# A change to a kernel

A Trainium2 kernel in raw Bass. Each change is traced through the code before it is run; then its result is given, and at the end why.

## The inputs

From the reference program:

~~~python
D_MODEL = 1024
BATCH = 1
SEQ = 256
DEPTH = 1
RET_HEADS = 4
RET_DK = 128
RET_DV = 256
RET_CHUNK = 128
ROPE_BASE = 10000.0
MOBA_HEADS = 8
MOBA_DH = 64
MOBA_BLOCK = 256
MOBA_TOPK = 3
MOBA_QBLOCK = 64
FFN_HIDDEN = ((8 * D_MODEL + 3 * 256 - 1) // (3 * 256)) * 256
RET_QK = RET_HEADS * RET_DK
RET_V = RET_HEADS * RET_DV
MOBA_W = MOBA_HEADS * MOBA_DH
IN_SPLITS = (RET_QK, RET_QK, RET_V, RET_V, MOBA_W, MOBA_W, MOBA_W, D_MODEL, D_MODEL)
IN_COLS = sum(IN_SPLITS)
RMS_EPS = 1e-6
GN_EPS = 1e-5
NEG = -1e30
DEPTH_2 = 2
N_A = DEPTH_2 // 2
N_B = DEPTH_2 - N_A
PLE_DIM = 256
FOX_HEADS = 16
FOX_HEAD_DIM = D_MODEL // FOX_HEADS
FOX_IN = 3 * D_MODEL + FOX_HEADS
FOX_GATE_BIAS = 3.0
MLA_HEADS = 16
QK_NOPE_DIM = 128
QK_ROPE_DIM = 64
V_HEAD_DIM = 128
Q_LORA_RANK = 384
KV_LORA_RANK = 256
ROPE_THETA = 10000.0
D_FF = 2816
BLOCK_Q = 128
LN_EPS = 1e-5
ALPHA = (2 * DEPTH_2) ** 0.25
BETA = (8 * DEPTH_2) ** -0.25
_drawn_inputs = setup_inputs
def setup_inputs(seed=0):
    out = dict(first_inputs(seed))
    for name, value in second_inputs(seed + 1).items():
        if name != "x":
            out[name + "_2"] = value
    return out
def setup_inputs(seed=0):
    import zlib
    import numpy as np
    out = dict(_drawn_inputs(seed))
    spreads = {}
    factors = {'norm1_w': 3.536,
     'q_norm_w': 8.0,
     'k_norm_w': 8.0,
     'norm2_w': 4.273,
     'ple_b_gate_2': 8.0,
     'fox_b_f_2': 44.36,
     'mla_q_norm_2': 8.0,
     'kv_norm_2': 8.0}
    for name, (base, spread) in spreads.items():
        noise = np.random.default_rng([zlib.crc32(name.encode()), seed]).standard_normal(out[name].shape)
        drawn = base * np.exp(spread * noise) if base else spread * noise
        out[name] = __import__('jax').numpy.asarray(drawn.astype(out[name].dtype))
    for name, factor in factors.items():
        out[name] = (out[name] * factor).astype(out[name].dtype)
    return out
~~~

## The kernel

This version passes the check below. Parts that the changes do not touch are left out, as marked.

~~~python
from contextlib import ExitStack
import math
import numpy as np
import concourse.bass as bass
from concourse import mybir
P = 128
T = 2
S = T * P
D = 1024
KD = D // P
CH = 512
RING = 3
UNIT = 2048
F_HID = 2816
HB = 256
FI = F_HID // HB
RET_H, RET_DK, RET_DV = 4, 128, 256
MOBA_H, MOBA_DH = 8, 64
FOX_H, FOX_DH = 16, 64
FOX_LO = 64
FOX_K = FOX_LO + FOX_H
MLA_H, NOPE, ROPE_D, VD = 16, 128, 64, 128
QL, KVL = 384, 256
PLE = 256
# ... lines 25 to 32 stand in the diff
ALU = mybir.AluOpType
ACT = mybir.ActivationFunctionType
AX_X = mybir.AxisListType.X
def shape_constants():
    c = {}
    c["ident"] = np.eye(P, dtype=np.float32)
    i = np.arange(P)
    c["mask"] = np.where(i[None, :] <= i[:, None], 0.0, NEG)
    lg = np.log1p(-np.exp2(-5.0 - np.arange(RET_H)))
    dec = np.zeros((P, RET_H, 3, P))
    for h in range(RET_H):
        diff = i[None, :] - i[:, None]
        own = np.where(diff >= 0, np.exp(np.maximum(diff, 0) * lg[h]), 0.0)
        dec[:, h, 0] = own
        dec[:, h, 1] = np.exp((diff + P) * lg[h])
        dec[:, h, 2] = own
    c["decay"] = (dec * RET_DK ** -0.5).reshape(P, RET_H * 3 * P)
    pos = np.arange(S).reshape(T, P).T
    def rope(half, base):
        inv = (base ** (-np.arange(half, dtype=np.float32) / np.float32(half))).astype(np.float32)
        ang = (pos[:, :, None].astype(np.float32) * inv).astype(np.float32)
        return np.cos(ang.astype(np.float64)), np.sin(ang.astype(np.float64))
    for name, half in (("rope_ret", RET_DK // 2), ("rope_mla", ROPE_D // 2)):
        cos, sin = rope(half, np.float32(10000.0))
        c[name] = np.concatenate([cos, cos, -sin, sin], 2).reshape(P, T * 4 * half)
    sel = np.zeros((FOX_K, FOX_H, P))
# ... lines 59 to 61 left out
    return {n: np.ascontiguousarray(a, dtype=np.float32) for n, a in c.items()}
def weight_units(w):
    units, at = [], {}
    def add(stage, kt, n, halves):
        at.setdefault(stage, []).append(len(units))
        units.append((stage, kt, n, halves))
# ... lines 68 to 75 left out
    def chunks(stage, m, k, c0, count, n=CH, per=4, first=0):
# ... lines 77 to 79 left out
    def ffn(f):
        for _ in range(3 * FI):
            add(f"ffn{f}", 0, 0, None)
# ... lines 83 to 91 left out
    ffn(0)
    ffn(1)
# ... lines 94 to 106 left out
    ffn(2)
    dense("ple_p0", w["ple_w_proj"][0], 0, 2, 0, D)
    chunks("ple_g0", w["ple_w_gate"][0], KD, 0, 2)
    chunks("kv_down", w["kv_w_down"], KD, 0, 1, n=KVL + ROPE_D)
    ffn(3)
    def kv_up(c):
        dense("kv_up", w["kv_w_up"], 0, 2, c * D, D)
    def uq(g):
        dense("uq", w["mla_w_uq"], 0, 3, g * QL, QL)
    for c in range(2):
        kv_up(c)
    chunks("dq", w["mla_w_dq"], KD, 0, 1, n=QL)
    kv_up(2)
    uq(0)
    kv_up(3)
    for g in range(1, 8):
        uq(g)
    for k0 in (0, 4):
        dense("mla_oa0", w["mla_w_o"], k0, 4, 0, CH)
    for k0 in (0, 4):
        dense("mla_oa1", w["mla_w_o"], k0, 4, CH, CH)
    for c in range(2):
        for k0 in (8, 12):
            dense(f"mla_ob{c}", w["mla_w_o"], k0, 4, c * CH, CH)
    ffn(4)
    dense("ple_p1", w["ple_w_proj"][1], 0, 2, 0, D)
    chunks("ple_g1", w["ple_w_gate"][1], KD, 0, 2)
    return units, at
def build(nc, dram, marks):
# ... lines 136 to 145 stand in the diff
            m = dram[f"ffn{n}_w_in"][l]
            ffn_w.append((m[:, 0:F_HID], m[:, F_HID:2 * F_HID], dram[f"ffn{n}_w_out"][l]))
    with ExitStack() as ctx:
        def sb(name, cols, dt=F32):
            return ctx.enter_context(nc.sbuf_tensor(name, [P, cols], dt))
        sems = {}
        def sem(name):
            sems[name] = ctx.enter_context(nc.semaphore(name))
            return sems[name]
        w_raw = [sb(f"w_raw{s}", UNIT) for s in range(RING)]
        w_hi = [sb(f"w_hi{s}", UNIT, F32R) for s in range(RING)]
        w_lo = [sb(f"w_lo{s}", UNIT, F32R) for s in range(RING)]
        x = sb("x", T * D)[:, :].rearrange("p (t n) -> p t n", t=T)
        xTh = sb("xTh", 16 * S, F32R)[:, :].rearrange("p (k n) -> p k n", k=16)
        fsel = xTh[0:FOX_K, 8:16, :].rearrange("p k (a n) -> p (k a) n", n=P)
        xTl = sb("xTl", 16 * S, F32R)[:, :].rearrange("p (k n) -> p k n", k=16)
        cqTh, cqTl = xTh[:, 13:16], xTl[:, 13:16]
        cTh = sb("cTh", 3 * S, F32R)[:, :].rearrange("p (k n) -> p k n", k=3)
        cTl = sb("cTl", 3 * S, F32R)[:, :].rearrange("p (k n) -> p k n", k=3)
        hTh = sb("hTh", 2 * S, F32R)[:, :].rearrange("p (k n) -> p k n", k=2)
        hTl = sb("hTl", 2 * S, F32R)[:, :].rearrange("p (k n) -> p k n", k=2)
        hLh, hLl = xTh[:, 8:10], xTl[:, 8:10]
        hid = sb("hid", 2 * S)[:, :].rearrange("p (k n) -> p k n", k=2)
        norm_c = hid.rearrange("p k n -> p (k n)")[:, 0:QL]
        tanh = sb("tanh", T * CH)[:, :].rearrange("p (t n) -> p t n", t=T)
        gb = sb("gb", 2 * D)[:, :].rearrange("p (a n) -> p a n", a=2)
# ... lines 172 to 193 left out
        class Carve:
            def __init__(self):
                self.at = 0
            def __call__(self, cols):
                self.at += cols
                assert self.at <= ARENA, self.at
                return arena[:, self.at - cols:self.at]
# ... lines 201 to 252 left out
        w_hi_done, w_used = sem("w_hi_done"), sem("w_used")
        w_lo_done = [sem(f"w_lo_done{s}") for s in range(RING)]
# ... lines 255 to 296 left out
        def _(sp):
# ... lines 298 to 300 left out
            def load(u):
                _, kt, n, halves = units[u]
                slot = w_raw[u % RING][:, 0:kt * n].rearrange("p (k n) -> p k n", k=kt)
                if u >= RING:
                    sp.wait_ge(w_lo_done[u % RING], u // RING)
                for (k0, k1), (n0, n1), src in halves:
                    sp.dma_start(slot[:, k0:k1, n0:n1], src).then_inc(w_loaded[u % RING], 16)
            def load_ffn(f):
                u0 = unit_at[f"ffn{f}"][0]
                gate, up, down = ffn_w[f]
                def columns(m, u_slot, need_lo, i):
                    if need_lo is not None:
                        sp.wait_ge(w_lo_done[u_slot], need_lo)
                    slot = w_raw[u_slot][:, :].rearrange("p (k n) -> p k n", k=KD)
                    src = m.rearrange("(k p) n -> p k n", p=P)
                    for k in (0, KD // 2):
                        sp.dma_start(slot[:, k:k + KD // 2], src[:, k:k + KD // 2, bass.ds(i * HB, HB)])\
                            .then_inc(w_loaded[u_slot], 16)
                def down_rows(u_slot, need_lo, i):
                    sp.wait_ge(w_lo_done[u_slot], need_lo)
                    slot = w_raw[u_slot][:, :].rearrange("p (k n) -> p k n", k=2)
                    for k in range(2):
                        sp.dma_start(slot[:, k], down[bass.ds(i * HB + k * P, P), :]).then_inc(w_loaded[u_slot], 16)
# ... lines 324 to 326 left out
                    columns(gate, (u0 + 2) % RING, i + (u0 - 1) // RING, i)
                    columns(up, u0 % RING, i + u0 // RING, i)
                    down_rows((u0 + 1) % RING, i + (u0 + 1) // RING, i - 1)
                u = u0 + 3 * FI - 1
                down_rows(u % RING, u // RING, FI - 1)
            for t in range(T):
                sp.dma_start(x[:, t], dram["x"][t * P:(t + 1) * P, :]).then_inc(x_loaded[t], 16)
            u = 0
            while u < N_UNITS:
                if units[u][3] is None:
                    load_ffn(int(units[u][0][3:]))
                    u += 3 * FI
                else:
                    load(u)
                    u += 1
                if u == 2:
                    for name, dst in CONSTS:
                        sp.dma_start(dst, const_src[name]).then_inc(const_loaded, 16)
            for t in range(T):
                need("sp", "norm", 9, t, 1)
                store_x(t)
            sp.wait_ge(out_stored, 16 * T)
        norm_src = [(dram["norm1_w"], None), (dram["norm2_w"], None)] + \
                   [(dram["ln_g"][l, j], dram["ln_b"][l, j]) for l in range(2) for j in range(4)]
        @block.gpsimd
        def _(pool):
# ... lines 353 to 364 stand in the diff
            return {"ret": ("gated", q, t), "moba": ("o", "moba", MOBA_H - 1), "mix": ("ev", f"moba_out{q}", t),
                    "fox": ("o", "fox", 8 * q + 7), "raw": ("ffn_out", 0, t)}.get(site, ("norm", site, t, q))
        O_BANK = [2, 3, 2, 3, 2, 1, 0, 1]
        def q_bank(g):
            return 0 if g else 4
        FOX_FILL = {0: ("fox_q1", 0), 2: ("fox_k1", 1), 3: ("fox_q2", 2), 4: ("fox_k2", 3), 8: ("fox_q3", 2),
                    9: ("fox_k3", 3)}
        @block.tensor
        def _(pe):
            ENG["pe"] = pe
            freed = {b: None for b in range(8)}
            def take(b, label):
                if freed[b]:
                    need("pe", *freed[b])
                freed[b] = label
            def transposes(b, free, label, pairs):
                take(b, free)
                for c, src in pairs:
                    mm = pe.matmul(bank[b][:, c:c + P], src, ident, is_transpose=True, start=True, stop=True)
                mm.then_inc(pe_done, mark("pe_done", *label))
            def mm3(out, ah, al, bh, bl, first, last):
                pe.matmul(out, ah, bh, start=first, stop=False)
                pe.matmul(out, ah, bl, start=False, stop=False)
                return pe.matmul(out, al, bh, start=False, stop=last)
            class Chunk:
                def __init__(self, stage, banks, src=None, slot0=0, half=None, ready=None):
                    self.us = unit_at[stage] if half is None else [unit_at[stage][half[0]]]
# ... lines 392 to 394 left out
                    self.kts = [units[u][1] for u in self.us]
                def run(self, *which, tiles=range(T)):
                    last = len(self.us) - 1
                    for t in tiles:
                        if which[0] == 0:
                            take(self.banks[t], ("ev", *self.name, t))
                        for w in which:
                            u, kt = self.us[w], self.kts[w]
                            n = units[u][2]
                            if t == 0:
                                pe.wait_ge(w_lo_done[u % RING], u // RING + 1)
                            wh, wl = (m[u % RING][:, 0:kt * n].rearrange("p (k n) -> p k n", k=kt)
                                      for m in (w_hi, w_lo))
                            c0 = 0 if self.half is None else self.half[1] * CH
                            cols = slice(c0, c0 + min(n, CH))
                            for j in range(kt):
# ... lines 411 to 414 left out
                                mm = mm3(bank[self.banks[t]][:, 0:cols.stop - cols.start], self.ah[:, a, tok],
                                         self.al[:, a, tok], wh[:, j, cols], wl[:, j, cols],
# ... lines 417 to 446 left out
            def ffn(f, site, src=None, mid=None):
                u0 = unit_at[f"ffn{f}"][0]
                g0 = f * FI
                assert 3 * FI == len(unit_at[f"ffn{f}"])
                def wide(slot, split, b):
                    pe.wait_ge(w_lo_done[slot], split)
                    wh, wl = (w[slot][:, :].rearrange("p (k m n) -> p k m n", k=KD, m=2) for w in (w_hi, w_lo))
# ... lines 454 to 458 left out
                def first(b, t):
                    u = u0 + b
                    if t == 0:
                        pe.wait_ge(w_lo_done[u % RING], u // RING + 1)
                    wh, wl = (w[u % RING][:, :].rearrange("p (k n) -> p k n", k=KD) for w in (w_hi, w_lo))
# ... lines 464 to 474 left out
                def down(slot, split, hh, hl, first, last, tiles=range(T)):
                    if tiles[0] == 0:
                        pe.wait_ge(w_lo_done[slot], split)
                    wh, wl = (w[slot][:, :].rearrange("p (k n) -> p k n", k=2) for w in (w_hi, w_lo))
                    for t in tiles:
                        tok = slice(t * P, (t + 1) * P)
                        for n in range(2):
                            cols = slice(n * CH, (n + 1) * CH)
                            for k in range(2):
                                mm = mm3(acc[:, t, cols], hh[:, k, tok], hl[:, k, tok], wh[:, k, cols],
                                         wl[:, k, cols], first and k == 0, last and k == 1)
# ... lines 486 to 524 left out
            def attention(name, heads, qk, v, dv, fill):
                def scores(h):
                    take(4 + h % 2, ("exp", name, h))
                    b = bank[4 + h % 2]
                    for t in range(T):
# ... lines 530 to 532 left out
                        *more, (q, k, _) = qk(h, t)
# ... lines 534 to 550 left out
                for s in range(heads + 2):
# ... lines 552 to 557 left out
                    for work in fill.get(s, ()):
# ... lines 559 to 570 left out
            rq = tile_steps("rq0", (0, 1), ready=0)
# ... lines 572 to 578 left out
            for h, stage in enumerate(("mq0", "mk0", "mv0", "rg0", "rg1")):
# ... lines 580 to 620 left out
            moba_out1 = Chunk("moba_out1", (2, 3))
            w_o0 = Chunk("w_o0", (0, 1), slot0=8, ready="mix")
            moba_out1.run(0, tiles=(0,))
            to_xT("mix", sga, (0,), b0=4)
            moba_out1.run(0, tiles=(1,))
# ... lines 626 to 630 left out
            ffn(0, 1, normed)
            for l in range(2):
# ... lines 633 to 641 left out
                ffn(1 + 2 * l, ("raw", 5)[l], (x, None)[l], turn_ckv if l else None)
                def kv(c):
                    u = unit_at["kv_up"][c]
                    pe.wait_ge(w_lo_done[u % RING], u // RING + 1)
                    wh, wl = (w[u % RING][:, :].rearrange("p (k h a n) -> p k h a n", k=2, h=4, a=2)
                              for w in (w_hi, w_lo))
# ... lines 648 to 665 left out
                if l == 0:
                    v4 = tile_steps("fox_v4", (2, 3), ready=2)
# ... lines 668 to 670 left out
                if l == 0:
                    v4[1]()
                    v4[2]()
                    u = unit_at["fox_f"][0]
                    take(4, ("fz",))
                    pe.wait_ge(w_lo_done[u % RING], u // RING + 1)
                    wh, wl = (w[u % RING][:, 0:KD * FOX_H].rearrange("p (k n) -> p k n", k=KD) for w in (w_hi, w_lo))
# ... lines 678 to 683 left out
                    def turned(stage, b):
                        u = unit_at[stage][0]
                        take(b, ("fT", stage))
                        pe.wait_ge(w_lo_done[u % RING], u // RING + 1)
                        wh, wl = (w[u % RING][:, :].rearrange("p (k m n) -> p k m n", k=KD, m=2) for w in (w_hi, w_lo))
# ... lines 689 to 709 left out
                    v5 = unit_steps("fox_v5", (0, 1))
                    o0, o1 = (unit_steps(f"fox_o{c}", b) for c, b in ((0, (0, 1)), (1, (2, 3))))
                    fill = {s: [lambda a=a: turned(*a)] for s, a in FOX_FILL.items()}
                    fill |= {5: [v5[0]], 6: [v5[1]], 11: [lambda: to_xT("fox", fo, (0,), b0=2)],
                             15: [lambda: need_xT("fox", (0,)), o0[0]], 16: [o1[0]]}
                    attention("fox", FOX_H, fox_qk, fox_v, FOX_DH, fill)
# ... lines 716 to 722 left out
                else:
# ... lines 724 to 735 left out
                    def uq(g):
                        u = unit_at["uq"][g]
                        pe.wait_ge(w_lo_done[u % RING], u // RING + 1)
                        wh, wl = (w[u % RING][:, 0:3 * QL].rearrange("p (k n) -> p k n", k=3) for w in (w_hi, w_lo))
# ... lines 740 to 764 left out
                    uq(0)
                    kv(3)
                    turn_q(0)
                    uq(1)
# ... lines 769 to 772 left out
                    fill = {s: [] for s in range(MLA_H + 2)}
                    for g in range(7):
                        fill[2 * g + 4].append(lambda g=g: turn_o(g))
                    for g in range(1, 8):
                        fill[2 * g - 2].append(lambda g=g: turn_q(g))
                    for g in range(2, 8):
                        fill[2 * g - 3].append(lambda g=g: uq(g))
                    oa = [unit_steps(f"mla_oa{c}", (2, 3)) for c in range(2)]
                    fill[13] += [lambda: [need("pe", "oT", g) for g in range(4)], oa[0][0]]
                    fill[15].append(oa[0][1])
                    fill[16].append(oa[1][0])
                    fill[17].append(oa[1][1])
                    attention("mla", MLA_H, mla_qk, lambda h, t: vv[:, t, h * VD:(h + 1) * VD], VD, fill)
# ... lines 786 to 798 left out
                ffn(2 + 2 * l, 3 + 4 * l, x)
# ... lines 800 to 811 left out
                if l == 0:
                    kv_down = tile_steps("kv_down0", (4, 5), ready=5)
# ... lines 814 to 817 left out
        def _(act):
            ENG["act"] = act
            split = [0]
            def split_to(n):
                while split[0] < min(n, N_UNITS):
                    u = split[0]
                    cols = units[u][1] * units[u][2] or UNIT
                    act.wait_ge(w_loaded[u % RING], 32 * (u // RING + 1))
                    if u >= RING:
                        act.wait_ge(w_used, u - RING + 1)
                    nc.scalar.activation(w_hi[u % RING][:, 0:cols], w_raw[u % RING][:, 0:cols], ACT.Copy)\
                        .then_inc(w_hi_done, 1)
                    split[0] += 1
            def ahead(stage, part=None):
                us = unit_at[stage]
                split_to((us[-1] if part is None else us[part]) + RING)
# ... lines 834 to 863 left out
            def norm_and_turn(site, rms=False, first=None, early=None, between=None, b0=0):
# ... lines 865 to 868 left out
                if early is not None:
                    split_to(early)
# ... lines 871 to 880 left out
            def ffn(f, mid=None):
                u0 = unit_at[f"ffn{f}"][0]
                g0 = f * FI
                def split_unit(slot, loaded, used):
                    act.wait_ge(w_loaded[slot], loaded)
                    act.wait_ge(w_used, used)
                    nc.scalar.activation(w_hi[slot][:, :], w_raw[slot][:, :], ACT.Copy).then_inc(w_hi_done, 1)
# ... lines 888 to 907 left out
                split_to(u0 + 3)
                half_tanh(0, u0 + 1)
                split_to(u0 + 4)
# ... lines 911 to 920 left out
                split_to(u0 + 3 * FI + 1)
            def attention(name, heads, scale, fill):
# ... lines 923 to 933 left out
                for s in range(heads + 3):
                    for work in fill.get(s - 1, ()):
# ... lines 936 to 948 left out
            norm_and_turn(0, rms=True, early=1, between=lambda: split_to(2), b0=4)
            split_to(3)
# ... lines 951 to 956 left out
            ahead("rq0")
            ahead("rk0")
            for n, stage in enumerate(("rv0", "rv1")):
# ... lines 960 to 966 left out
            for n, stage in enumerate(("mq0", "mk0")):
# ... lines 968 to 988 left out
            ahead("rg0", 0)
            keep_ro(2)
            gate("rg0", (2, 3), lambda t: tanh[:, t])
# ... lines 992 to 1004 left out
            split_to(unit_at["ga0"][0] + RING)
            attention("moba", MOBA_H, MOBA_DH ** -0.5,
                      {0: [lambda: keep_gate("ga", 0)], 1: [lambda: split_to(unit_at["ga1"][0] + RING)],
                       2: [lambda: keep_gate("ga", 1)], 3: [lambda: split_to(unit_at["gb0"][0] + RING)],
                       4: [lambda: keep_gate("gb", 0), lambda: xT_evac("ret", (0,), slot0=8)],
                       6: [lambda: xT_evac("ret", (1,), slot0=8, b0=2)],
                       8: [lambda: split_to(unit_at["gb1"][0] + RING)], 9: [lambda: keep_gate("gb", 1)]})
            ahead("ret_out0")
            xT_evac("moba", (0,), b0=4)
            for stage in ("ret_out1", "moba_out0", "moba_out1"):
# ... lines 1015 to 1017 left out
            split_to(unit_at["ffn0"][0] + 1)
            root_table()
            norm_and_turn(1, rms=True, early=unit_at["ffn0"][0] + 2, b0=4)
            load_norm(2)
            ffn(0)
            for l in range(2):
                if l == 0:
                    split_to(unit_at["ffn1"][0] + 2)
# ... lines 1026 to 1028 left out
                if l == 1:
                    ahead("kv_down0")
                    for t in range(T):
                        need("act", "full", "kv_down0", t)
# ... lines 1033 to 1040 left out
                ffn(1 + 2 * l, keep_ckv if l else None)
                def keep_kv(c):
                    ahead("kv_up", c)
# ... lines 1044 to 1055 left out
                if l == 0:
# ... lines 1057 to 1082 left out
                    u5, uo = unit_at["fox_v5"][0], unit_at["fox_o0"][0]
                    fill = {s: [lambda a=a: keep_turned(*a)] for s, a in FOX_FILL.items()}
                    fill |= {5: [lambda: split_to(u5 + RING)], 6: [lambda: keep_fv(5, 0)],
                             11: [lambda: xT_evac("fox", (0,), b0=2)], 15: [lambda: split_to(uo + 3)],
                             16: [lambda: split_to(uo + 4)]}
                    attention("fox", FOX_H, FOX_DH ** -0.5, fill)
                    xT_evac("fox", (1,), b0=4)
                    split_to(unit_at["ffn2"][0] + 1)
                else:
# ... lines 1092 to 1120 left out
                    ahead("uq", 0)
# ... lines 1122 to 1124 left out
                    ahead("uq", 1)
                    keep_q(1)
                    fill = {s: [] for s in range(MLA_H + 2)}
                    for g in range(7):
                        fill[2 * g + 4].append(lambda g=g: keep_oT(g))
                    for g in range(1, 8):
                        fill[2 * g - 2].append(lambda g=g: keep_qT(g))
                    for g in range(2, 8):
                        fill[2 * g - 3] += [lambda g=g: ahead("uq", g), lambda g=g: keep_q(g)]
                    for s, (c, k) in zip((13, 15, 16, 17), ((0, 0), (0, 1), (1, 0), (1, 1))):
                        fill[s].append(lambda c=c, k=k: split_to(unit_at[f"mla_oa{c}"][k] + RING))
                    attention("mla", MLA_H, (NOPE + ROPE_D) ** -0.5, fill)
                    keep_oT(7)
                    ahead("mla_ob0")
                split_to(unit_at[f"ffn{2 + 2 * l}"][0] + 1)
                root_table()
                norm_and_turn(3 + 4 * l, early=unit_at[f"ffn{2 + 2 * l}"][0] + 2, b0=4)
# ... lines 1142 to 1144 left out
                ffn(2 + 2 * l)
# ... lines 1146 to 1153 left out
                        go(("ev", f"ple_p{l}", c, t), pp[:, t, c * CH:(c + 1) * CH], bank[4 + 2 * c + t], scale=0.5)
                norm_and_turn(4 + 4 * l, early=unit_at[f"ple_p{l}"][0] + 3,
                              between=lambda: [keep_ple_p(c) for c in range(2)])
                load_norm(5 + 4 * l)
                def ptanh(c, t):
                    need("act", "pz", l, c, t)
                    go(("ptanh", l, c, t), tanh[:, t], pz[:, t], ACT.Tanh, scale=0.5)
                def last_tanh():
                    ptanh(1, 1)
                    act.wait_ge(act_done, counts["act_done"])
                    root_table()
                ahead(f"ple_g{l}0")
                for t in range(T):
                    ptanh(0, t)
                last = unit_at[f"ple_g{l}1"][1]
                split_to(last + 2)
                ptanh(1, 0)
                root_table()
                norm_and_turn(5 + 4 * l, first=last_tanh, early=last + 3)
                if l == 0:
                    load_norm(6)
                    act.dma_start(norm_c[:, 0:KVL], bcast_rows(dram["kv_norm"], KVL)).then_inc(aux_loaded, 16)
        @block.vector
        def _(dve):
            ENG["dve"] = dve
            split = [0]
# ... lines 1180 to 1188 stand in the diff
                                        w_hi[slot][:, 0:cols].bitcast(F32), ALU.subtract)\
                    .then_inc(w_lo_done[slot], 1)
            def ahead(stage, part=None):
                us = unit_at[stage]
                split_to((us[-1] if part is None else us[part]) + RING)
            def did(ins, *label):
                ins.then_inc(dve_done, mark("dve_done", *label))
            def settle():
                dve.wait_ge(dve_done, counts["dve_done"])
            def rsqrt(n, label=()):
                v, y, a, b = (r[:, 0:n] for r in (rs_v, rs_y, rs_a, rs_b))
                settle()
                did(nc.vector.tensor_scalar(a.bitcast(I32), v.bitcast(I32), 1, None, ALU.logical_shift_right))
                settle()
                did(nc.vector.tensor_scalar(y.bitcast(I32), a.bitcast(I32), -1.0, float(0x5F3759DF), ALU.mult, ALU.add))
                for step in range(3):
                    settle()
                    did(nc.vector.tensor_tensor(a, y, y, ALU.mult))
                    settle()
                    did(nc.vector.scalar_tensor_tensor(out=b, in0=a, scalar=-0.5, in1=v, op0=ALU.mult, op1=ALU.mult))
                    settle()
                    did(nc.vector.scalar_tensor_tensor(out=y, in0=b, scalar=1.5, in1=y, op0=ALU.add, op1=ALU.mult),
                        *(label if step == 2 else ()))
                settle()
            def xT_evac(site, qs_=(0, 1), slot0=0, b0=0, scale=None, tiles=range(T)):
                for t in tiles:
                    for q in qs_:
# ... lines 1216 to 1219 left out
                        if scale is None:
                            did(nc.vector.tensor_tensor(xTl[sl], src, xTh[sl].bitcast(F32), ALU.subtract),
                                "xT", site, t, q)
                        else:
                            did(nc.vector.scalar_tensor_tensor(out=xTl[sl], in0=src, scalar=scale,
                                                               in1=xTh[sl].bitcast(F32), op0=ALU.mult,
                                                               op1=ALU.subtract), "xT", site, t, q)
            def add(t, n, alpha, product, *label):
                cols = slice(n * CH, (n + 1) * CH)
                did(nc.vector.scalar_tensor_tensor(out=x[:, t, cols], in0=x[:, t, cols], scalar=alpha, in1=product,
                                                   op0=ALU.mult, op1=ALU.add,
                                                   accum_out=row_sum[:, 2 * t + n:2 * t + n + 1]), *label)
            def norm_and_turn(site, finish, rms=False, b0=0, middle=None):
# ... lines 1233 to 1262 left out
                def apply(t, q):
                    cols = slice(q * CH, (q + 1) * CH)
                    if rms:
                        did(nc.vector.scalar_tensor_tensor(out=normed[:, t, cols], in0=x[:, t, cols],
                                                           scalar=rstd[:, t:t + 1], in1=gb[:, 0, cols],
                                                           op0=ALU.mult, op1=ALU.mult), "norm", site, t, q)
                    else:
                        did(nc.vector.scalar_tensor_tensor(out=x[:, t, cols], in0=part(t, q), scalar=rstd[:, t:t + 1],
                                                           in1=gb[:, 1, cols], op0=ALU.mult, op1=ALU.add),
# ... lines 1272 to 1289 left out
            def ffn(f, alpha, mid=None):
                u0 = unit_at[f"ffn{f}"][0]
# ... lines 1292 to 1304 left out
                def hT_rest(i, hh, hl):
                    dve.wait_ge(hT_hi, i + (g0 + 1))
                    nc.vector.tensor_tensor(hl, hid, hh.bitcast(F32), ALU.subtract).then_inc(hT_lo, 1)
                def step(i, last=False):
                    dve.wait_ge(hT_lo, i + g0)
                    dve.wait_ge(w_hi_done, i * 3 + (u0 + 2))
                    lo((u0 + 4) % RING)
                    hidden(i)
                    dve.wait_ge(w_hi_done, i * 3 + (u0 + 3))
                    lo((u0 + 5) % RING)
# ... lines 1315 to 1318 left out
                    dve.wait_ge(w_hi_done, i * 3 + (u0 + 4))
                    lo((u0 + 6) % RING)
                    hT_rest(i, hTh, hTl)
                split_to(u0 + 3)
# ... lines 1323 to 1328 left out
                split_to(u0 + 4)
                dve.wait_ge(hT_hi, g0 + 1)
                nc.vector.tensor_tensor(hTl, halves(bank[3]), hTh.bitcast(F32), ALU.subtract).then_inc(hT_lo, 1)
# ... lines 1332 to 1336 left out
                split_to(u0 + 3 * FI + 1)
# ... lines 1338 to 1342 left out
            def attention(name, heads, out, dv, fill):
# ... lines 1344 to 1363 left out
                for s in range(heads + 3):
                    if s < heads:
                        soft(s)
                    for work in fill.get(s - 1, ()):
# ... lines 1368 to 1371 left out
            def x_tile(t):
                dve.wait_ge(x_loaded[t], 16)
                if t:
                    split_to(1)
            norm_and_turn(0, x_tile, rms=True, b0=4)
            split_to(3)
            dve.wait_ge(const_loaded, N_CONST)
            for n, stage in enumerate(("rq0", "rk0")):
# ... lines 1380 to 1440 left out
            ahead("rg0", 0)
            ret_moments(2)
            ahead("rg0")
# ... lines 1444 to 1456 left out
            for h in range(RET_H):
                for t in range(T):
                    r = ro[:, t, h * RET_DV:(h + 1) * RET_DV]
                    did(nc.vector.tensor_scalar(r, r, mv_[:, 2 * h + t, 0:1], rs_y[:, 2 * h + t:2 * h + t + 1],
                                                ALU.subtract, ALU.mult))
# ... lines 1462 to 1472 left out
            split_to(unit_at["ga0"][0] + RING)
            fill = {s: [lambda u=u: split_to(u + RING)] for s, u in
                    zip((0, 1, 2, 3, 4, 8, 9), [*unit_at["ga0"], *unit_at["ga1"], *unit_at["gb0"], *unit_at["gb1"]][1:])}
            fill[5] = [lambda: xT_evac("ret", (0,), slot0=8)]
            fill[6] = [lambda: xT_evac("ret", (1,), slot0=8, b0=2)]
            attention("moba", MOBA_H, lambda h, t: mo[:, t, h * MOBA_DH:(h + 1) * MOBA_DH], MOBA_DH,
                      fill)
# ... lines 1480 to 1499 left out
            def update(stage, alpha, banks=(0, 1)):
                for t in range(T):
                    add_chunk(stage, 0, t, banks, alpha)
                split_to(unit_at[f"{stage}1"][-1] + 2)
# ... lines 1504 to 1509 left out
            finish = ffn(0, 1.0)
            for t in range(T):
                finish(t)
            for l in range(2):
                if l == 0:
                    xT_evac("raw", b0=4)
                if l == 1:
                    ahead("kv_down0")
# ... lines 1518 to 1522 left out
                    for t in range(T):
# ... lines 1524 to 1529 left out
                        for a in range(2):
                            did(nc.vector.tensor_tensor(z[:, 0, a], b[:, a], r[:, a], ALU.mult))
                            did(nc.vector.tensor_tensor(z[:, 1, a], b[:, 1 - a], r[:, 2 + a], ALU.mult),
                                *(("ev", "kv_down0", t) if a else ()))
# ... lines 1534 to 1536 left out
                        did(nc.vector.tensor_copy(kr[:, t, ROPE_D:], kr[:, t, 0:ROPE_D]), "ckv", t)
                def ckv_rest():
                    for t in range(T):
                        need("dve", "krT", t)
                        did(nc.vector.tensor_tensor(cTl[:, 0:2, t * P:(t + 1) * P],
                                                    bank[2 + t][:, 0:2 * P].rearrange("p (k n) -> p k n", k=2),
                                                    cTh[:, 0:2, t * P:(t + 1) * P].bitcast(F32), ALU.subtract),
                            "ckvT", t)
                norm_and_turn(2 + 4 * l, ffn(1 + 2 * l, ALPHA, ckv_rest if l else None), b0=4)
                if l == 0:
                    ahead("fox_v4")
                    ahead("fox_f")
                    need("dve", "fox_f")
                    did(nc.vector.tensor_scalar(fg[:, 0], bank[4][0:FOX_H, 0:S], fox_b, None, ALU.add), "fz")
                    need("dve", "fexp")
                    did(nc.vector.tensor_scalar(fg[:, 3], fg[:, 2], 1.0, None, ALU.add), "fexp1")
                    did(nc.vector.tensor_scalar(fg[:, 0], fg[:, 0], 0.0, None, ALU.min))
                    settle()
                    need("dve", "fln")
                    did(nc.vector.tensor_tensor_scan(fg[:, 1], fg[:, 0], fg[:, 3], 0.0, ALU.add, ALU.subtract), "cumf")
                    ahead("fox_q0")
                    ahead("fox_k0")
                    need("dve", "ncumh")
                    lo_rows = slice(FOX_LO, FOX_K)
                    did(nc.vector.tensor_tensor(cTh[lo_rows, 0, :], fg[:, 1], cTh[0:FOX_H, 0, :].bitcast(F32),
                                                ALU.subtract))
# ... lines 1563 to 1571 stand in the diff
                    split_to(unit_at["ffn2"][0] + 1)
                    finish = update("fox_o", ALPHA)
                else:
                    ahead("dq0")
                    for t in range(T):
                        need("dve", "cqsq", t)
                    did(nc.vector.tensor_scalar(rs_v[:, 0:T], stats[:, 0:T], 1.0 / QL, RMS_EPS, ALU.mult, ALU.add))
                    rsqrt(T)
                    dve.wait_ge(aux_loaded, 64)
                    for t in range(T):
                        did(nc.vector.scalar_tensor_tensor(out=cq[:, t], in0=bank[4 + t][:, 0:QL],
# ... lines 1583 to 1589 stand in the diff
                                                    bank[6 + t][:, 0:3 * P].rearrange("p (k n) -> p k n", k=3),
                                                    cqTh[:, :, t * P:(t + 1) * P].bitcast(F32), ALU.subtract),
                            "cqT", t)
                    def rope_q(g):
                        for t in range(T):
                            need("dve", "qn", g, t)
                            b = bank[q_bank(g) + t][:, 0:QL].rearrange("p (h n) -> p h n", h=2)[:, :, NOPE:]
                            r = rope_mla[:, t].rearrange("p (a n) -> p a n", a=4)
                            o = qs[:, t, 2 * NOPE:].rearrange("p (h n) -> p h n", h=2)
                            z = kr[:, t].rearrange("p (h n) -> p h n", h=2)
                            for a in range(2):
                                lo_, hi_ = slice(32 * a, 32 * a + 32), slice(32 - 32 * a, 64 - 32 * a)
                                rb = [r[:, q].unsqueeze(1).broadcast_to([P, 2, 32]) for q in (a, 2 + a)]
                                did(nc.vector.tensor_tensor(o[:, :, lo_], b[:, :, lo_], rb[0], ALU.mult))
                                did(nc.vector.tensor_tensor(z[:, :, lo_], b[:, :, hi_], rb[1], ALU.mult))
                            settle()
                            did(nc.vector.tensor_tensor(qs[:, t, 2 * NOPE:], qs[:, t, 2 * NOPE:], kr[:, t], ALU.add),
                                "qs", g, t)
                    def rest_oT(g):
                        need("dve", "oTh", g)
                        did(nc.vector.tensor_tensor(xTl[:, 2 * g:2 * g + 2, :],
# ... lines 1611 to 1623 stand in the diff
                    attention("mla", MLA_H, lambda h, t: mlo[:, (h // 2) % 2, t, (h % 2) * VD:(h % 2 + 1) * VD], VD, fill)
                    rest_oT(7)
                    ahead("mla_ob0")
                    finish = update("mla_ob", 1.0, (4, 5))
                norm_and_turn(3 + 4 * l, finish, b0=4)
                need("dve", "pTh", l)
                did(nc.vector.tensor_tensor(cTl[:, 0:2, :], bank[2].rearrange("p (k n) -> p k n", k=2),
                                            cTh[:, 0:2, :].bitcast(F32), ALU.subtract), "pT", l)
                add_ffn = ffn(2 + 2 * l, ALPHA)
                def finish_ffn(t):
                    if t:
                        split_to(unit_at[f"ple_p{l}"][0] + 2)
                    add_ffn(t)
                norm_and_turn(4 + 4 * l, finish_ffn)
                ahead(f"ple_p{l}")
                dve.wait_ge(aux_loaded, (32, 80)[l])
                def ple_gate(c, t):
                    need("dve", "full", f"ple_g{l}{c}", t)
                    if c:
                        need("dve", "ptanh", l, 0, t)
                    did(nc.vector.tensor_tensor(pz[:, t], bank[2 * c + t], pb[:, c * CH:(c + 1) * CH], ALU.add),
                        "pz", l, c, t)
                    note(("ev", f"ple_g{l}{c}", t), "dve_done", counts["dve_done"])
                def ple_add(c, t):
                    cols = slice(c * CH, (c + 1) * CH)
                    need("dve", "ptanh", l, c, t)
                    need("dve", "ev", f"ple_p{l}", c, t)
                    did(nc.vector.scalar_tensor_tensor(out=tanh[:, t], in0=tanh[:, t], scalar=1.0,
                                                       in1=pp[:, t, cols], op0=ALU.add, op1=ALU.mult))
# ... lines 1653 to 1659 left out
                split_to(unit_at[f"ple_g{l}1"][1] + 2)
# ... lines 1661 to 1663 left out
def kernel(**inputs):
    import concourse.bacc as bacc
    from concourse.bass_utils import run_bass_kernel_spmd
    a = {n: np.asarray(v) for n, v in inputs.items()}
# ... lines 1668 to 1682 left out
    arrays = {f"in_{n}": np.ascontiguousarray(v) for n, v in arrays.items()}
    def program(marks):
        nc = bacc.Bacc("TRN2", target_bir_lowering=False, num_devices=1)
        dram = {n[3:]: nc.dram_tensor(n, v.shape, mybir.dt.from_np(v.dtype), kind="ExternalInput").ap()
                for n, v in arrays.items()}
        dram["out"] = nc.dram_tensor("out_x", (S, D), F32, kind="ExternalOutput").ap()
        return nc, build(nc, dram, marks)
    _, marks = program({})
# ... lines 1691 to 1694 left out
~~~

## The check

Each version is built for the chip and then run in the instruction-level simulator with its race detector on. The run must end, and the outputs must be finite and agree with the reference within bounds. A version can fail by a data race, a semaphore race, a deadlock, NaN or inf, wrong values, a read of memory that it has not written, or a refusal by the build. The simulator fills memory that was never written with NaN and refuses most reads of bytes that still belong to an earlier tile.

## Change 1, to the kernel above

~~~diff
--- before.py
+++ after.py
@@ -25,8 +25,6 @@
 RMS_EPS, LN_EPS, GN_EPS = 1e-6, 1e-5, 1e-5
 ALPHA = float((2 * 2) ** 0.25)
 NEG = -1e30
-POOL_STAGES = ("kv_down0", "kv_up", "fox_q1", "fox_k1", "fox_q2", "fox_k2", "fox_v5", "fox_q3", "fox_k3", "uq",
-               "mla_oa0", "mla_oa1")
 F32 = mybir.dt.float32
 F32R = mybir.dt.float32r
 I32 = mybir.dt.int32
@@ -136,10 +134,6 @@
     found = {}
     units, unit_at = weight_units(dram)
     N_UNITS = len(units)
-    pool_units = {u for u, unit in enumerate(units) if unit[0] in POOL_STAGES}
-    pool_units |= {unit_at[f"ffn{f}"][0] + 1 for f in range(5)}
-    pool_units |= {unit_at[stage][i] for stage, i in (("rq0", 1), ("rg0", 1), ("moba_out1", 0), ("fox_v4", 1),
-                                                      ("ple_g00", 1), ("ple_g10", 1))}
     ffn_w = [(dram["w_ffn_gate"], dram["w_ffn_up"], dram["w_ffn_down"])]
     for l in range(2):
         for n in (1, 2):
@@ -353,12 +347,6 @@
             ENG["pool"] = pool
             pool.memset(eps[:, 0:1], LN_EPS).then_inc(eps_set, 1)
             pool.memset(eps[:, 1:2], RMS_EPS).then_inc(eps_set, 1)
-            for u, unit in enumerate(units):
-                if u in pool_units:
-                    cols, slot = unit[1] * unit[2] or UNIT, u % RING
-                    pool.wait_ge(w_hi_done, u + 1)
-                    pool.tensor_tensor(w_lo[slot][:, 0:cols], w_raw[slot][:, 0:cols],
-                                       w_hi[slot][:, 0:cols].bitcast(F32), ALU.subtract).then_inc(w_lo_done[slot], 1)
         def gb_count(site):
             return 16 * (site + 1) if site < 2 else 32 * site
         def site_ready(site, t, q):
@@ -1180,9 +1168,8 @@
             def split_to(n):
                 while split[0] < min(n, N_UNITS):
                     u = split[0]
-                    if u not in pool_units:
-                        dve.wait_ge(w_hi_done, u + 1)
-                        lo(u % RING, units[u][1] * units[u][2] or UNIT)
+                    dve.wait_ge(w_hi_done, u + 1)
+                    lo(u % RING, units[u][1] * units[u][2] or UNIT)
                     split[0] += 1
             def lo(slot, cols=UNIT):
                 nc.vector.tensor_tensor(w_lo[slot][:, 0:cols], w_raw[slot][:, 0:cols],
@@ -1563,9 +1550,11 @@
                     did(nc.vector.scalar_tensor_tensor(out=cTh[lo_rows, 1, :], in0=fg[:, 1], scalar=-1.0,
                                                        in1=cTh[0:FOX_H, 1, :].bitcast(F32), op0=ALU.mult,
                                                        op1=ALU.subtract), "cum")
-                    uo = unit_at["fox_o0"][0]
+                    u5, uo = unit_at["fox_v5"][0], unit_at["fox_o0"][0]
                     attention("fox", FOX_H, lambda h, t: fo[:, t, h * FOX_DH:(h + 1) * FOX_DH], FOX_DH,
-                              {10: [lambda: split_to(uo + 1)], 11: [lambda: split_to(uo + 2)],
+                              {s: [lambda st=st: ahead(st)] for s, (st, _) in FOX_FILL.items()} |
+                              {5: [lambda: split_to(u5 + RING)], 6: [lambda: ahead("fox_v5")],
+                               10: [lambda: split_to(uo + 1)], 11: [lambda: split_to(uo + 2)],
                                12: [lambda: xT_evac("fox", (0,), b0=2)], 15: [lambda: split_to(uo + 3)],
                                16: [lambda: split_to(uo + 4)]})
                     xT_evac("fox", (1,), b0=4)
@@ -1583,7 +1572,7 @@
                                                            scalar=rs_y[:, t:t + 1], in1=norm_c,
                                                            op0=ALU.mult, op1=ALU.mult), "cqn", t)
                         note(("ev", "dq0", t), "dve_done", counts["dve_done"])
-                    ahead("kv_up", 3)
+                    ahead("kv_up", 2)
                     for t in range(T):
                         need("dve", "cqTh", t)
                         did(nc.vector.tensor_tensor(cqTl[:, :, t * P:(t + 1) * P],
@@ -1611,13 +1600,18 @@
                                                     bank[O_BANK[g]].rearrange("p (k n) -> p k n", k=2),
                                                     xTh[:, 2 * g:2 * g + 2, :].bitcast(F32), ALU.subtract), "oT", g)
                     rope_q(0)
+                    ahead("uq", 0)
+                    ahead("kv_up", 3)
                     rope_q(1)
+                    ahead("uq", 1)
                     fill = {s: [] for s in range(MLA_H + 2)}
                     for g in range(7):
                         fill[2 * g + 4].append(lambda g=g: rest_oT(g))
                     for g in range(2, 8):
-                        fill[2 * g - 3].append(lambda g=g: rope_q(g))
+                        fill[2 * g - 3] += [lambda g=g: rope_q(g), lambda g=g: ahead("uq", g)]
+                    fill[13].append(lambda: split_to(unit_at["mla_oa0"][0] + RING))
                     fill[15] += [lambda t=t: add_chunk("mla_oa", 0, t, (2, 3), ALPHA) for t in range(T)]
+                    fill[15].append(lambda: split_to(unit_at["mla_oa0"][1] + RING))
                     fill[16].append(lambda: ahead("mla_oa1", 0))
                     fill[17] += [lambda t=t: add_chunk("mla_oa", 1, t, (2, 3), ALPHA) for t in range(T)]
                     fill[17].append(lambda: ahead("mla_oa1"))
~~~

### Trace

1. The diff, hunk by hunk.
- Hunk 1 deletes `POOL_STAGES`; hunk 2 deletes `pool_units`.
- Hunk 3 deletes the GpSimd loop that wrote `w_lo[slot]` and incremented `w_lo_done[slot]`.
- Hunk 4 makes the Vector `split_to` wait on `w_hi_done` and call `lo` for every unit.
- Hunk 5 adds Vector `ahead`/`split_to` calls to the fox attention fill, at 0, 2, 3, 4, 5, 6, 8, 9.
- Hunk 6 turns `ahead("kv_up", 3)` into `ahead("kv_up", 2)`.
- Hunk 7 adds `ahead` for uq 0, kv_up 3, uq 1, each uq g, and `split_to` at fills 13 and 15.

2. Counts on `w_lo_done`. Each unit still gives exactly one increment on `w_lo_done[u % RING]`. The load waits `u // RING`, the matmuls wait `u // RING + 1`. Unit 4 sits in slot 1: its load needs 1 (unit 1), its matmul needs 2. The FFN loop always did its own `lo` for u0+4 onwards. The one FFN unit on GpSimd was u0+1, and `split_to(u0 + 3)` on the Vector engine now takes it (before `ffn(3)`, `ahead("kv_down0")` already has). Counts agree, and one producer in unit order replaces two.

3. Operand and memory order. `lo` is a Vector `tensor_tensor` subtract with the same three SBUF operands. It waits `w_hi_done >= u+1`; Scalar gave that increment after `act.wait_ge(w_used, u - RING + 1)`, so TensorE is done with the old `w_lo` of that slot. For unit 7 that is `w_used >= 5`, so unit 4 in the same slot is used. The raw bytes are held until `w_lo_done`. No unordered pair appears. GpSimd keeps only its two memsets; no wait is orphaned.

4. The real question is deadlock: `lo` for a former GpSimd unit now sits in the Vector engine's strict FIFO. `split_to(n)` ends on unit n-1, whose high half needs every unit up to n-4 used. If a former GpSimd unit is followed by an old Vector unit in the same call, the later wait was already at least as strong. Only trailing units add a wait, and only units split late can starve TensorE.

5. Start of the kernel. `split_to(1)` inside `x_tile`, then `split_to(3)`: units 1 and 2 have no `w_used` wait (u < 3). Scalar does `split_to(2)` between tiles and `split_to(3)` after. `rq0` unit 1 gets its low half only after the norm. Does TensorE need it before tile 1 is transposed? The body of `tile_steps` is left out. The same question holds for `fox_v4` unit 1: `v4[1]()` and `v4[2]()` follow the left-out lines, so only the first step can come earlier. If that step uses unit 0 alone, which `split_to(u0 + 3 * FI + 1)` covers, nothing starves. The printed lines do not show a failure.

6. Ple units. `ahead("ple_p0")` ends on the second unit of `ple_g00`, two after the ple_p unit, and needs only the FFN units used. Scalar splits it inside the norm with `early=unit_at[...] + 3`. That closes.

7. Fox, before attention. Taking q0=0, k0=1, q1=2, k1=3, q2=4, k2=5, v5=6,7, q3=8, k3=9, o0[0]=10, o1[0]=11 (the unit list is left out; this order is taken from the fill). `ahead("fox_k0")` now ends on 3 and needs unit 0 used. It stands before the "cum" writes. A cycle would need TensorE or Scalar to wait for "cum" before `turned` of q0; these lines are left out, but the visible reader of such rows, the scores, comes after q0 and k0 anyway.

8. Fox attention by hand. Vector runs `soft(s)` and then fill s-1; Scalar's loop takes fill s-1 at the top of the same trip.
- Fill 0, `ahead("fox_q1")`: ends on 4, needs unit 1 used.
- Fill 2: ends on 5, needs 2, used at TensorE fill 0. Fill 3: ends on 6, needs 3, used at fill 2.
- Fill 4: ends on 7, needs 4 (fill 3). Fill 5: `split_to(9)` ends on 8, needs 5 (fill 4).
- Fill 6: ends on 9, needs 6 (fill 5). Fill 8: ends on 10, needs 7 (fill 6). Fill 9: ends on 11, needs 8 (fill 8).

Each low half also precedes its use: 5 is made at fill 2 and used at fill 4, 9 at fill 6 and used at 9.

9. Does Scalar issue the matching high halves at those fills? `split_to(u5 + RING)` stands at its fill 5. Fills 6, 8 and 9 rest on `keep_fv` and `keep_turned`, whose bodies are left out. If `keep_fv(5, 0)` did not go to unit 9, Vector would stall at fill 6. The later `split_to(uo + 1)` at fill 10 shows that Scalar was already that far by then, so the turned stages must split ahead. No printed line contradicts the match.

10. MLA setup. kv_up0=0, kv_up1=1, dq=2,3 (taking two dq units), kv_up2=4, uq0=5, kv_up3=6, uq1=7, uq2=8, uq3=9. The FFN tail covers 0. `ahead("dq0")` is `split_to(6)`: ends on 5, needs 0..2 used. Low half 1 now appears only here, after the norm. A `kv(1)` on TensorE placed before the norm's transposes would hang; its place is left out, so this stays open. `kv` reads `cTh`/`cTl`, which `ckv_rest` finished earlier, so `kv(0)` and `kv(1)` can otherwise run.

11. `ahead("kv_up", 2)` is `split_to(7)`: ends on 6, needs 3 used. The old argument 3 would end on 8 and need unit 5, uq(0), used. uq(0) needs "cqT", which Vector writes afterwards: a certain hang, which the changed argument avoids. Then `rope_q(0)` needs uq(0), whose low half is done. `ahead("uq", 0)` ends on 7 and needs 4; `ahead("kv_up", 3)` ends on 8 and needs 5; `rope_q(1)` needs low half 7, done; `ahead("uq", 1)` ends on 9 and needs 6. TensorE's `uq(0)`, `kv(3)`, `turn_q(0)`, `uq(1)` fit this order.

12. MLA attention. g=2, fill 1: ends on uq4, needs uq1 used; uq2's low half predates fill 1. Middle, g=5, fill 7: ends on uq7, needs uq4 (fill 5). g=7, fill 11: ends on oa0[1], needs uq6 (fill 9). Fill 13: ends on oa1[0], needs uq7 (fill 11). Fill 15: ends on oa1[1], needs oa0[0], used at fill 13; TensorE uses oa1[1] at 17. Scalar puts `ahead("uq", g)` before `keep_q(g)` and has the same splits at 13 and 15. This closes.

13. Names. `FOX_FILL` is defined in `build`'s scope; the two dict operands have disjoint keys (0,2,3,4,8,9 against 5,6,10,11,12,15,16), so no fill is lost. `st=st` binds per entry. `u5` is defined before use.

14. Weighing. No fault is established. The riskiest new access is the Vector low split in front of work TensorE needs; in the visible MLA part `ahead("kv_up", 2)` and the split order close it. The remaining risk is a hang at `kv(1)`, at a `tile_steps` first step or at `keep_fv`, all in left-out lines. The forecast is a pass, with deadlock as the alternative.

Verdict before the run: it passes the check (chance of passing: 77 in 100).

### Result

The version passed the check. It also gave the right result on a Trainium2 chip.

## Why change 1 passed

A near version deadlocked:

~~~text
DeadlockException: Deadlock detected!
simulate(): machine quiescent with 46 timeline(s) still parked — deadlock:
  core 0 I-307: parked on SemWait { wait: SyncWait { sync_type: semaphore, id: 106, ant_name: Some("w_lo_done1"), wait_mode: sem_ge_imm, wait_value: Some(37), wait_reg: None }, receive_overhead_ns: 0 }
  core 0 I-3226: parked on SemWait { wait: SyncWait { sync_type: semaphore, id: 106, ant_name: Some("w_lo_done1"), wait_mode: sem_ge_imm, wait_value: Some(37), wait_reg: None }, receive_overhead_ns: 29 }
~~~

From that version to this one (the hunks that bear on the fault; 2 others are left out):

~~~diff
--- before.py
+++ after.py
@@ -1551,7 +1551,9 @@
                                                        in1=cTh[0:FOX_H, 1, :].bitcast(F32), op0=ALU.mult,
                                                        op1=ALU.subtract), "cum")
-                    uo = unit_at["fox_o0"][0]
+                    u5, uo = unit_at["fox_v5"][0], unit_at["fox_o0"][0]
                     attention("fox", FOX_H, lambda h, t: fo[:, t, h * FOX_DH:(h + 1) * FOX_DH], FOX_DH,
-                              {10: [lambda: split_to(uo + 1)], 11: [lambda: split_to(uo + 2)],
+                              {s: [lambda st=st: ahead(st)] for s, (st, _) in FOX_FILL.items()} |
+                              {5: [lambda: split_to(u5 + RING)], 6: [lambda: ahead("fox_v5")],
+                               10: [lambda: split_to(uo + 1)], 11: [lambda: split_to(uo + 2)],
                                12: [lambda: xT_evac("fox", (0,), b0=2)], 15: [lambda: split_to(uo + 3)],
                                16: [lambda: split_to(uo + 4)]})
~~~

The place most likely to break is the fox attention. Vector now makes every low half, and its queue is strict FIFO. `ahead("fox_k0")` splits up to `k0 + 2`, which in `FOX_FILL` order is `fox_k1`. `fox_q2`, needed by TensorE at fill 3, is the first unit without a low half. The added `{s: [lambda st=st: ahead(st)] for s, (st, _) in FOX_FILL.items()}` makes it at fill 0, and the entries at 5 and 6 carry on through `fox_k3`.

The near version's next Vector split there is `split_to(uo + 1)` at fill 10. TensorE would stop at `fox_q2`, later scores would never come, and Vector would never reach fill 10.

The message fits. `w_lo_done1` at 37 is a matmul wait for unit 109 (`109 // 3 + 1`) or a load wait for unit 112. Counting two units per `KD` chunk puts `fox_q2` at 109, which is likely, since the unit list is partly left out. The two parked waits are then likely TensorE and the SP load.

The deciding rule comes from the code: each low half must be issued on Vector before any Vector work that depends on TensorE using it. Strict FIFO comes from the Trainium skill's TensorE page. The `kv_up` and `uq` lines guard the same hazard later; their absence alone was not run.

The trace in hindsight. The forecast was right. Step 8 decided it, with steps 11 and 12 doing the same for MLA. Recounted: `fox_q2` low half at the `fox_q1` split (fill 0), used at fill 3; `ahead("kv_up", 2)` ends on 6 and needs 3; fill 11 ends on the second `mla_oa0` unit and needs `uq` 6. Steps 5, 9 and 10 rested on left-out bodies, and step 7 took the unit order from the fill. The pass settles the doubts about the `tile_steps` first steps, `keep_fv` and `kv(1)`: none hangs. Step 11's hang with the old argument is sound on the printed waits, given that `uq(0)` waits for "cqT", but it was not run.

To carry over. When one engine's weight splits move into another engine's in-order queue, check for each moved unit that its split is issued before its first use and before any work on that queue that depends on that use, and that the split itself waits only on units that can already have been used.
